# A change to a kernel

A Trainium2 kernel in raw Bass. Each change is traced through the code before it is run; then its result is given, and at the end why.

## The inputs

From the reference program:

~~~python
D_MODEL = 1024
BATCH = 1
SEQ = 256
DEPTH = 1
DEC_BATCH = 8
DEC_SEQ = 16
PAST_LEN = 128
CHUNK = 64
D_RNN = D_MODEL
N_LRU_BLOCKS = 16
LRU_BLOCK = D_RNN // N_LRU_BLOCKS
CONV_WIDTH = 4
LRU_C = 8.0
MLP_CHUNK = 128
N_MLP_GROUPS = 4
MLP_GROUP_DIM = D_MODEL // 8
D_MLP = N_MLP_GROUPS * MLP_GROUP_DIM
SPLITS = (D_RNN, 2 * D_RNN, 2 * D_RNN + D_MLP, 2 * D_RNN + 2 * D_MLP, 2 * D_RNN + 2 * D_MLP + D_MODEL)
N_IN = 2 * D_RNN + 2 * D_MLP + 2 * D_MODEL
N_EXPERTS = 32
TOP_K = 4
D_EXPERT = D_MODEL
SWIGLU_LIMIT = 7.0
SWIGLU_ALPHA = 1.702
MOE_BLOCK = 128
RMS_EPS = 1e-6
LN_EPS = 1e-5
kernel_name = "hawk_gmlp_moe_streaming_step"
_drawn_inputs = setup_inputs
def setup_inputs(seed: int = 0) -> dict:
    key = jax.random.key(seed)
    ks = iter(jax.random.split(key, 40))
    def nrm(shape, scale):
        return jax.random.normal(next(ks), shape, jnp.float32) * scale
    u_a = jax.random.uniform(next(ks), (DEPTH, D_RNN), jnp.float32, minval=0.9, maxval=0.999)
    return {
        "x_prompt": nrm((BATCH, SEQ, D_MODEL), 1.0),
        "x_sample": nrm((DEC_BATCH, DEC_SEQ, D_MODEL), 1.0),
        "state_conv": nrm((DEPTH, DEC_BATCH, CONV_WIDTH - 1, D_RNN), 1.0),
        "state_h": nrm((DEPTH, DEC_BATCH, D_RNN), 0.5),
        "norm1_g": 1.0 + nrm((DEPTH, D_MODEL), 0.02),
        "w_in": nrm((DEPTH, D_MODEL, N_IN), D_MODEL ** -0.5),
        "conv_w": nrm((DEPTH, CONV_WIDTH, D_RNN), CONV_WIDTH ** -0.5),
        "conv_b": nrm((DEPTH, D_RNN), 0.01),
        "w_rg": nrm((DEPTH, N_LRU_BLOCKS, LRU_BLOCK, LRU_BLOCK), LRU_BLOCK ** -0.5),
        "b_rg": nrm((DEPTH, D_RNN), 0.01),
        "w_ig": nrm((DEPTH, N_LRU_BLOCKS, LRU_BLOCK, LRU_BLOCK), LRU_BLOCK ** -0.5),
        "b_ig": nrm((DEPTH, D_RNN), 0.01),
        "lru_lambda": jnp.log(u_a) - jnp.log1p(-u_a),
        "ln_v_g": 1.0 + nrm((DEPTH, D_MLP), 0.02),
        "ln_v_b": nrm((DEPTH, D_MLP), 0.01),
        "w_s": nrm((DEPTH, N_MLP_GROUPS, MLP_CHUNK, MLP_CHUNK), MLP_CHUNK ** -0.5),
        "b_s": 1.0 + nrm((DEPTH, N_MLP_GROUPS, MLP_CHUNK), 0.1),
        "w_proj_a": nrm((DEPTH, D_RNN, D_MODEL), D_RNN ** -0.5),
        "w_proj_b": nrm((DEPTH, D_MLP, D_MODEL), D_MLP ** -0.5),
        "w_out": nrm((DEPTH, D_MODEL, D_MODEL), D_MODEL ** -0.5),
        "norm2_g": 1.0 + nrm((DEPTH, D_MODEL), 0.02),
        "w_router": nrm((DEPTH, D_MODEL, N_EXPERTS), D_MODEL ** -0.5),
        "b_router": nrm((DEPTH, N_EXPERTS), 0.01),
        "w_gate_up": nrm((DEPTH, N_EXPERTS, D_MODEL, 2 * D_EXPERT), D_MODEL ** -0.5),
        "b_gate_up": nrm((DEPTH, N_EXPERTS, 2 * D_EXPERT), 0.01),
        "w_down": nrm((DEPTH, N_EXPERTS, D_EXPERT, D_MODEL), D_EXPERT ** -0.5),
        "b_down": nrm((DEPTH, N_EXPERTS, D_MODEL), 0.01),
        "final_norm_g": 1.0 + nrm((D_MODEL,), 0.02),
    }
def setup_inputs(seed=0):
    import zlib
    import numpy as np
    out = dict(_drawn_inputs(seed))
    spreads = {}
    factors = {'b_rg': 23.801,
     'b_ig': 15.854,
     'ln_v_g': 2.831,
     'ln_v_b': 4.607,
     'b_gate_up': 8.0,
     'b_down': 8.0,
     'final_norm_g': 9.685}
    for name, (base, spread) in spreads.items():
        noise = np.random.default_rng([zlib.crc32(name.encode()), seed]).standard_normal(out[name].shape)
        drawn = base * np.exp(spread * noise) if base else spread * noise
        out[name] = __import__('jax').numpy.asarray(drawn.astype(out[name].dtype))
    for name, factor in factors.items():
        out[name] = (out[name] * factor).astype(out[name].dtype)
    return out
~~~

## The kernel

This version passes the check below. Parts that the changes do not touch are left out, as marked.

~~~python
from contextlib import ExitStack
import concourse.bass as bass
from concourse import mybir
ALU = mybir.AluOpType
ACT = mybir.ActivationFunctionType
F32 = mybir.dt.float32
F32R = mybir.dt.float32r
BF16 = mybir.dt.bfloat16
I32 = mybir.dt.int32
U32 = mybir.dt.uint32
AX_X = mybir.AxisListType.X
P = 128
D = 1024
CB = D // P
# ... lines 15 to 17 left out
TT = T // P
# ... lines 19 to 26 left out
RMS_EPS, LN_EPS = 1e-6, 1e-5
KB = 4
UC = 512
MIX_RING = 2
MIX_SPLIT = 3
SLOTS = 64
RING_AT = (65536, 73728, 81920, 90112, 155648, 163840, 49152, 57344, 0, 8192, 16384, 24576, 32768, 40960, 139264, 147456)
RINGS = len(RING_AT)
# ... lines 35 to 39 left out
WO_U = PA_U + 4
MIX_U = WO_U + 4
EXP_U = 12
WIDE_RANKS, SOLO_RANK, HALF_RANK = ((2, NE - 1), (3, NE - 2)), 4, NE - 3
PAIR_RANKS = [(r, r + 1) for r in range(5, HALF_RANK - 1, 2)]
PAIR, SOLO, HALF, WIDE = ((64, 0), (64, 1)), ((128, 0),), ((64, 0), (64, 0)), ((96, 0), (32, 1))
UNITS = ([((0, 1), PAIR)] + [(r, PAIR) for r in PAIR_RANKS[0:3]] + [(r, WIDE) for r in WIDE_RANKS] + [(r, PAIR) for r in PAIR_RANKS[3:5]]
         + [((SOLO_RANK,), SOLO)] + [(r, PAIR) for r in PAIR_RANKS[5:10]] + [((HALF_RANK,), HALF)] + [(r, PAIR) for r in PAIR_RANKS[10:12]])
NU = len(UNITS)
# ... lines 49 to 52 left out
LOADS = [EXP_U * sum(len(r) for r, _ in UNITS[:i_]) for i_ in range(NU + 1)]
# ... lines 54 to 57 left out
TABLE_ROWS = {1: (0, 5), 2: (10, 15), 3: (20,)}
LAST_ORDER = ((0, 0), (1, 0), (2, 0), (0, 1), (1, 1), (2, 1))
OVER_GROUP = 8
OVER_GROUPS = -(-(T * TOPK // (SLOTS + 1)) // OVER_GROUP)
OVER_N = OVER_GROUP * OVER_GROUPS + 1
COMBINE_BANKS = (4, 6, 4)
def landings(place):
    if place % 2 == 0:
        return place // RINGS + 1
    return sum(1 for f in FINE for q in range(PLACES[f], min(PLACES[f + 1], place + 1)) if q >= 0 and q % RINGS == place % RINGS)
def strips(shape):
    w = NE if shape is WIDE else SLOTS
    owner = [x for width, x in shape for _ in range(width // w)]
    return [(w * i, w, x) for i, x in enumerate(owner)]
# ... lines 72 to 82 left out
):
    base = (nc.sbuf_base + 31) // 32 * 32
    with ExitStack() as ctx:
        def at(name, offset, shape, dt=F32):
            return nc.alloc_sbuf_tensor_at(name, shape, dt, offset=base + offset)
        def sem(name):
            return ctx.enter_context(nc.semaphore(name))
        split = at("split", 0, [P, MIX_SPLIT, 2, KB, UC], F32R)
# ... lines 91 to 93 left out
        wexp = [w[:, 2 * D * i:2 * D * i + 2 * D] for w in wtwo for i in range(2)]
# ... lines 95 to 106 left out
        xt = at("xt", 102400, [P, CB, P])
# ... lines 108 to 115 left out
        act_t = at("act_t", 176128, [P, CB, P])
        gate_a = at("gate_a", 151552, [P, CB, T])
        xs = at("xs", 151552, [P, TT, D])
        scale = at("scale", 139264, [P, TT, P])
# ... lines 120 to 136 left out
        pick = at("pick", 186880, [P, TT, P])
# ... lines 138 to 149 left out
        fnb = at("fnb", 205824, [P, D])
        rows = at("rows", 209920, [ROWS, P])
        ident = at("ident", 210432, [P, P])
# ... lines 153 to 163 left out
        ones_b = at("ones_b", 101504, [P, P], BF16)
        onehot = at("onehot", 101760, [P, NE])
        zero_b = at("zero_b", 98944, [P, UC], BF16)
# ... lines 167 to 186 left out
        groups = at("groups", 189184, [1, OVER_GROUPS])
        group_n = at("group_n", 189216, [1, 1])
        over_v = at("over_v", 188416, [1, 3 * NE])
# ... lines 190 to 195 stand in the diff
        rt = small[:, 192:256]
        n2c = small[:, 256:264]
        n2p = small[:, 264:272]
        ps = ctx.enter_context(nc.psum_tensor("ps", [P, 8, 512], F32))
        x_loaded, rows_loaded = [sem(f"x_loaded{t}") for t in range(TT)], sem("rows_loaded")
        state_loaded, lruw_loaded, ws_loaded, ln_loaded = sem("state_loaded"), sem("lruw_loaded"), sem("ws_loaded"), sem("ln_loaded")
        late_loaded, y_loaded, bias_loaded = sem("late_loaded"), sem("y_loaded"), sem("bias_loaded")
# ... lines 203 to 209 stand in the diff
        zeroed = sem("zeroed")
        squared, rstd_in, rstd_out, scale_ready = sem("squared"), sem("rstd_in"), sem("rstd_out"), sem("scale_ready")
# ... lines 212 to 238 left out
        gathered, xt_ready, tg_ready, pick_tg_ready, out_ready, combined, y_added, gcol_ready = (
            sem("gathered"), sem("xt_ready"), sem("tg_ready"), sem("pick_tg_ready"), sem("out_ready"), sem("combined"),
            sem("y_added"), sem("gcol_ready"))
        wexp_used, gu_mm, clipped, up_clipped, silu_done, act_ready, act_turned, act_t_high, act_t_low = (
# ... lines 243 to 249 stand in the diff
        sq3, r3_in, r3_out, out_final, stored = (
            sem("sq3"), sem("r3_in"), sem("r3_out"), [sem(f"out_final{t}") for t in range(TT)], sem("stored"))
        def halves(w):
# ... lines 253 to 271 left out
        def exp_two(e, m):
            if m < CB // 2:
                return wgu_two[bass.ds(e, 1), m].rearrange("o p n -> (o p) n")
            return wdn_two[bass.ds(e, 1), m - CB // 2].rearrange("o p n -> (o p) n")
# ... lines 276 to 283 left out
        def _(sp):
# ... lines 285 to 339 left out
            def load_pass(unit, later, ids, ring, last=False):
                for n in range(0, EXP_U * len(ids), 2):
                    m, x, slot = n // 2 // len(ids), n // 2 % len(ids), (unit + n) % RINGS
                    sp.wait_ge(wexp_used, later + (unit + n - ring(n) + 2))
                    if last and m == CB // 2 - 1:
                        sp.dma_start(wexp[slot][:], exp_two(ids[x], m)[:, 0:2 * D]).then_inc(exp_landed[slot], 16)
                        if x == len(ids) - 1:
                            for z in range(len(ids)):
                                sp.dma_start(wexp[slot + 1 - 2 * (x - z)][:], exp_two(ids[z], m)[:, 2 * D:4 * D]).then_inc(last_gate_up, 16)
                        continue
                    if last and m == EXP_U // 2 - 1:
                        sp.dma_start(wexp[slot][:], exp_two(ids[x], m)[:, 0:2 * D]).then_inc(exp_landed[slot], 16)
                        continue
                    sp.dma_start(wtwo[slot // 2][:], exp_two(ids[x], m)).then_inc(exp_landed[slot], 16)
# ... lines 354 to 367 left out
            for it in range(OVER_AT + 1, LAST):
                if it in FINE:
                    load_fine(LOADS[it], PLACES[it], later, ranked(it))
                else:
# ... lines 372 to 381 stand in the diff
            for c in range(2):
                sp.wait_ge(out_final[2], c + 1)
                sp.dma_start(y_sample.rearrange("b s d -> (b s) d")[:, UC * c:UC * c + UC], y[:, 2, UC * c:UC * c + UC]).then_inc(stored, 16)
            sp.wait_ge(stored, 9 * 16)
        @block.gpsimd
        def _(pool):
            step = [0]
            def link(ins):
                step[0] += 1
                ins.then_inc(pool_step, 1)
                pool.wait_ge(pool_step, step[0])
            link(pool.memset(ident[:], 0.0))
            pool.affine_select(out=ident[:], in_=ident[:], compare_op=ALU.not_equal, fill=1.0, base=0,
                               pattern=[[-1, P]], channel_multiplier=1).then_inc(const_ready, 1)
            pool.memset(lruw[:], 0.0).then_inc(zeroed, 1)
            pool.memset(ws_raw[:, 1], 0.0).then_inc(zeroed, 1)
            pool.memset(xpad[:, :, 0:CW - 1], 0.0).then_inc(const_ready, 1)
# ... lines 399 to 449 left out
            def picks(it, shape):
                pool.wait_ge(column_ready, it)
                pool.sem_inc(column_seen, 1)
                for t in range(TT):
                    s0 = 0
# ... lines 455 to 477 left out
            def prepare(it, unit):
                ranks, shape = UNITS[unit]
                ids = [pool.value_load(order_i[0:1, r:r + 1], min_val=0, max_val=NE - 1) for r in ranks]
# ... lines 481 to 507 left out
        def _(act):
# ... lines 509 to 589 left out
            def square(k, t):
# ... lines 591 to 594 left out
                act.activation(squares[:, UC * (n % 2):UC * (n % 2) + UC], y[:, t, UC * k:UC * k + UC], ACT.Square,
                               accum_out=rt[:, 48 + n:49 + n]).then_inc(sq2, 1)
            def evacuate_turned(k, t):
                act.wait_ge(y_turned, TT * k + t + 1)
                act.activation(yt[:, 4 * k:4 * k + 4, t * P:(t + 1) * P],
                               ps[:, 4 + t, :].rearrange("p (c t) -> p c t", t=P), ACT.Copy).then_inc(yt_ready, 1)
            def normalise(t):
                act.activation(xn2[:, t, :], y[:, t, :], ACT.Copy, scale=rt[:, 8 + t:9 + t]).then_inc(xn2_ready, 1)
# ... lines 603 to 608 left out
            square(1, 1)
            act.wait_ge(r2_in, 1)
            act.activation(rt[:, 8:10], rt[:, 4:6], ACT.Sqrt).then_inc(r2_out, 1)
            evacuate_turned(1, 1)
            act.wait_ge(quarters_mm, 1)
            act.activation(logits_q[:], ps[:, 3, 0:T], ACT.Copy).then_inc(quarters_ready, 1)
            act.wait_ge(unit_used, MIX_U)
            act.wait_ge(r2_out, 1)
            normalise(0)
            square(1, 2)
            normalise(1)
            act.wait_ge(r2_in, 2)
            act.activation(rt[:, 10:11], rt[:, 6:7], ACT.Sqrt).then_inc(r2_out, 1)
            act.wait_ge(r2_out, 2)
            normalise(2)
            act.preload_act_table(ACT.Exp)
            act.wait_ge(top_ready, TT)
# ... lines 626 to 628 left out
            def evacuate_tokens(it, halves_, gain):
                for k in halves_:
                    act.wait_ge(gathered, it * 2 + (k + 1))
                    for c in range(4):
# ... lines 633 to 648 stand in the diff
                    for c in range(2):
                        act.wait_ge(last_mm, c + 1)
                        act.activation(out_h[:, UC * c:UC * c + UC], ps[:, 6 + c, :], ACT.Copy, scale=gate_now[:, 0:1]).then_inc(last_high, 1)
                    return
                act.wait_ge(wexp_used, used + EXP_U * loads)
                act.activation(out_h[:], ps[:, 6:8, :].rearrange("p a b -> p (a b)"), ACT.Copy, scale=gate_now[:, 0:1]).then_inc(out_high, 1)
            act.wait_ge(stored, 5 * 16)
            act.wait_ge(n2p_loaded, 16)
            act.wait_ge(gathered, 2)
# ... lines 658 to 674 left out
            for i, (t, c) in enumerate(LAST_ORDER):
# ... lines 676 to 678 left out
                if n >= 2:
                    act.wait_ge(sq3, n - 1)
                act.activation(squares3[:, n % 2], ps[:, 2 * t + c, :], ACT.Square,
                               accum_out=rt[:, 32 + TT * c + t:33 + TT * c + t]).then_inc(sq3, 1)
# ... lines 683 to 688 stand in the diff
            def link(ins):
                step[0] += 1
                ins.then_inc(dve_step, 1)
                dve.wait_ge(dve_step, step[0])
            def low(n):
                dve.wait_ge(high_done, n + 1)
                dve.tensor_tensor(split_l[:, n % MIX_SPLIT], raw[:, n % MIX_RING],
                                  split_h[:, n % MIX_SPLIT].bitcast(F32), ALU.subtract).then_inc(low_done, 1)
            def token_scale(t):
                dve.wait_ge(rstd_out, t + 1)
                dve.tensor_scalar(scale[:, t, :], ident[:], st8[:, 8 + t:9 + t], None, ALU.mult).then_inc(scale_ready, 1)
            dve.wait_ge(const_ready, 1)
            for t in range(TT):
# ... lines 702 to 705 left out
                if t == 1:
                    dve.wait_ge(rows_turned, 1)
                    link(dve.tensor_copy(cols[:], ps[:, 7, T:T + N2_R]))
                    dve.tensor_copy(n2c, ps[:, 7, T + N2_R:T + ROWS]).then_inc(rows_copied, 1)
            def low_part(j):
                dve.wait_ge(high_done, 1)
                dve.tensor_tensor(split_l[:, 0, j], raw[:, 0, j], split_h[:, 0, j].bitcast(F32),
                                  ALU.subtract).then_inc(low_first if j < KB - 1 else low_done, 1)
# ... lines 714 to 742 left out
            def lru(hf):
                cs = slice(4 * hf, 4 * hf + 4)
# ... lines 745 to 764 left out
            def lru_split(hf):
                cs = slice(4 * hf, 4 * hf + 4)
# ... lines 767 to 863 left out
            def add_mix(k, t):
                wait_part(dve, wo_mm, TT, k, t, WO_U + 2 * k + 1)
                dve.tensor_tensor(y[:, t, UC * k:UC * k + UC], y[:, t, UC * k:UC * k + UC], ps[:, 4 * (1 - k) + t, :],
                                  ALU.add).then_inc(y_ready, 1)
            def mean_square(ts, squared_parts, done):
# ... lines 869 to 872 left out
                dve.reciprocal(rt[:, 4 + n:4 + m], rt[:, 4 + n:4 + m]).then_inc(r2_in, 1)
            def top_four(t):
                dve.wait_ge(r2_out, 1 if t < 2 else 2)
                dve.wait_ge(logits_mm, t + 1)
                link(dve.scalar_tensor_tensor(out=lg[:, t], in0=ps[:, LOGIT_BANKS[t], 0:NE], scalar=rt[:, 8 + t:9 + t], in1=brb[:],
                                              op0=ALU.mult, op1=ALU.add))
                link(dve.max(mx[:, t, :], lg[:, t, :]))
                link(dve.memset(mx[:, t, TOPK:8], 3.0e38))
                link(dve.match_replace(lgr[:, t], mx[:, t, :], lg[:, t], -3.0e38))
                dve.tensor_tensor(mask[:, t], lg[:, t], lgr[:, t], ALU.not_equal).then_inc(mask_ready, 1)
                dve.tensor_scalar(rt[:, 16 + t:17 + t], mx[:, t, 0:1], -1.0, None, ALU.mult).then_inc(top_ready, 1)
# ... lines 884 to 891 left out
            dve.tensor_tensor(wr[:], wr[:], n2c.unsqueeze(2).broadcast_to([P, CB, NE]), ALU.mult).then_inc(wr_ready, 1)
            dve.wait_ge(late_loaded, 4 * 16)
            link(dve.tensor_copy(bdn_hl[:], bdn[:]))
            link(dve.tensor_tensor(bdn_hl[NE:2 * NE, :], bdn[NE:2 * NE, :], bdn_hl[NE:2 * NE, :].bitcast(F32), ALU.subtract))
            add_mix(1, 0)
            add_mix(1, 1)
            mean_square(slice(0, 2), TT + 2, 1)
            top_four(0)
            top_four(1)
            add_mix(1, 2)
            def positions(t):
                dve.wait_ge(pos_mm, t + 1)
                dve.wait_ge(mask_ready, t + 1)
                link(dve.scalar_tensor_tensor(out=pos_q[:, t], in0=mask[:, t], scalar=FAR, in1=ps[:, POS_BANKS[t], P:P + NE],
                                              op0=ALU.mult, op1=ALU.add))
                return dve.tensor_tensor(pick[:, t].rearrange("p (x s) -> p x s", x=2), iota_p[:, 0:SLOTS].unsqueeze(1).broadcast_to([P, 2, SLOTS]),
                                         pos_q[:, t, 0:2].unsqueeze(2).broadcast_to([P, 2, SLOTS]), ALU.is_equal)
            dve.wait_ge(const_ready, 6)
            positions(0).then_inc(pick_early, 1)
            positions(1).then_inc(pick_early, 1)
            for half in range(2):
                dve.wait_ge(y_turned, 2 * TT)
                dve.tensor_copy(yt[:, 4 + 2 * half:6 + 2 * half, 2 * P:3 * P],
                                ps[:, 6, 256 * half:256 * half + 256].rearrange("p (c t) -> p c t", t=P)).then_inc(yt_ready, 1)
            mean_square(slice(2, 3), 2 * TT, 2)
            top_four(2)
            positions(2).then_inc(pick_ready, 1)
            dve.wait_ge(stored, 5 * 16)
            dve.wait_ge(gathered, 1)
            for c in range(4):
                i_ = dve.tensor_scalar(xt[:, c, :], ps[:, 2, c * P:(c + 1) * P], n2c[:, c:c + 1], None, ALU.mult)
            i_.then_inc(xt_first, 1)
            dve.wait_ge(pos_mm, TT + 1)
            dve.tensor_copy(cnt[:], ps[:, COUNT_BANK, P:P + NE])
            dve.wait_ge(top_exp, 1)
            link(dve.tensor_tensor(ex[:], ex[:], mask[:], ALU.mult))
            link(dve.tensor_reduce(rt[:, 20:20 + TT], ex[:], AX_X, ALU.add))
            link(dve.reciprocal(rt[:, 24:24 + TT], rt[:, 20:20 + TT]))
            link(dve.tensor_tensor(gat[:], ex[:], rt[:, 24:24 + TT].unsqueeze(2).broadcast_to([P, TT, NE]), ALU.mult))
            dve.tensor_scalar(gtab[:, :, :, 0], gat[:], 1.0 / ALPHA, None, ALU.mult).then_inc(gtab_ready, 1)
            dve.tensor_copy(gat3[:], gat[:].unsqueeze(2).broadcast_to([P, TT, 3, NE])).then_inc(gat3_ready, 1)
            def token_gates(it, split, first=False):
# ... lines 934 to 940 left out
                dve.tensor_copy(tg[split:P, 0:1], ps[split:P, b, 2:3]).then_inc(tg_ready, 1)
# ... lines 942 to 946 left out
            dve.tensor_tensor(gat_t[2 * NE:3 * NE, :], ps[2 * NE:3 * NE, 6, 0:T], gat_t[2 * NE:3 * NE, :].bitcast(F32),
                              ALU.subtract).then_inc(gat_ready, 1)
# ... lines 949 to 996 left out
            def add_to_tokens(it, t):
                dve.wait_ge(combined, it * TT + (t + 1))
                b = COMBINE_BANKS[t]
                dve.tensor_tensor(y[:, t, :], y[:, t, :], ps[:, b:b + 2, :].rearrange("p a b -> p (a b)"), ALU.add).then_inc(y_added, 1)
# ... lines 1001 to 1006 stand in the diff
                for j in range(1 if half else 2):
                    if j == 0 and not half:
# ... lines 1009 to 1012 left out
                    dve.tensor_scalar(u1[:, j], ps[:, 2 + j, :], LIMIT, -LIMIT, ALU.min, ALU.max).then_inc(up_clipped, n)
                    dve.wait_ge(up_clipped, it * 2 + (j + 1))
                    dve.wait_ge(silu_done, it * 2 + (j + 1))
                    dve.scalar_tensor_tensor(out=u1[:, j], in0=u1[:, j], scalar=1.0, in1=g1[:, j],
                                             op0=ALU.add, op1=ALU.mult).then_inc(act_ready, n)
                dve.wait_ge(act_turned, it * 2 + 2)
                if half:
                    dve.nop().then_inc(act_t_low, 1)
                else:
                    dve.tensor_copy(act_t[:, 4:8, :].rearrange("p c s -> p (c s)"), ps[:, 1, :]).then_inc(act_t_low, 1)
# ... lines 1023 to 1025 left out
                if not split:
                    dve.wait_ge(gate_ready, it + 1)
                    for c in range(2):
                        dve.wait_ge(last_high, c + 1)
                        dve.scalar_tensor_tensor(out=out_l[:, UC * c:UC * c + UC], in0=ps[:, 6 + c, :], scalar=gate_now[:, 0:1],
                                                 in1=out_h[:, UC * c:UC * c + UC].bitcast(F32), op0=ALU.mult, op1=ALU.subtract).then_inc(last_low, 1)
# ... lines 1032 to 1035 left out
                dve.scalar_tensor_tensor(out=out_l[:], in0=ps[:, 6:8, :].rearrange("p a b -> p (a b)"), scalar=gate_now[:, 0:1],
                                         in1=out_h[:].bitcast(F32), op0=ALU.mult, op1=ALU.subtract).then_inc(out_ready, 1)
# ... lines 1038 to 1042 left out
            with dve.Fori(0, OVER_GROUPS) as a:
                with dve.If(a < groups_on):
                    for b in range(OVER_GROUP):
                        experts_pass(a * OVER_GROUP + (OVER_AT + b), a * (OVER_GROUP * EXP_U) + (LOADS[OVER_AT] + b * EXP_U), 1, split_of(OVER_AT))
                dve.nop()
            for it in range(OVER_AT, NU):
# ... lines 1049 to 1072 stand in the diff
        @block.tensor
        def _(pe):
            def three(out, a_h, a_l, b_h, b_l, start, stop):
# ... lines 1076 to 1078 left out
            pe.wait_ge(const_ready, 1)
# ... lines 1080 to 1087 left out
            pe.transpose(ps[:, 7, T:T + ROWS], rows[:], ident[0:ROWS, 0:ROWS]).then_inc(rows_turned, 1)
# ... lines 1089 to 1166 left out
            pe.wait_ge(const_ready, 4)
# ... lines 1168 to 1188 left out
            def mix_tokens(k, h, t, js=range(KB)):
                n = WO_U + 2 * k + h
                pe.wait_ge(low_done, n + 1)
                pe.wait_ge(mrg_ready, 4 * (h + 1))
                for j in js:
                    ts_ = slice(t * P, (t + 1) * P)
                    i_ = three(ps[:, 4 * (1 - k) + t, :], mrg_h[:, KB * h + j, ts_], mrg_l[:, KB * h + j, ts_],
                               split_h[:, n % MIX_SPLIT, j, :], split_l[:, n % MIX_SPLIT, j, :],
                               h == 0 and j == 0, h == 1 and j == KB - 1)
                if js[-1] == KB - 1:
                    if t == TT - 1:
                        i_.then_inc(unit_used, 1)
                    elif h:
                        i_.then_inc(wo_mm, 1)
            def turn_tokens(k, t):
# ... lines 1204 to 1230 left out
            mix_tokens(1, 1, 1)
            turn_tokens(1, 0)
            mix_tokens(1, 0, 2, range(0, 2))
            turn_tokens(1, 1)
            mix_tokens(1, 0, 2, range(2, 4))
            pe.wait_ge(yt_ready, TT + 2)
            router_strips(1, 2).then_inc(quarters_mm, 1)
            mix_tokens(1, 1, 2, range(0, 2))
            pe.wait_ge(quarters_ready, 1)
            pe.wait_ge(const_ready, 5)
            for t in range(TT):
                i_ = pe.matmul(ps[:, LOGIT_BANKS[t], 0:NE], logits_q[:, t * P:(t + 1) * P], onehot[:], start=True, stop=t < 2)
                if t < 2:
                    i_.then_inc(logits_mm, 1)
            mix_tokens(1, 1, 2, range(2, 4))
            def count_before(s_):
                pe.wait_ge(mask_ready, s_ + 1)
                for t in range(s_, TT):
                    i_ = pe.matmul(ps[:, POS_BANKS[t], P:P + NE], tri[:] if s_ == t else ones_b[:], mask[:, s_, :], start=s_ == 0, stop=s_ == t)
                    if t == s_:
                        i_.then_inc(pos_mm, 1)
            def first_tokens(t, cs):
                pe.wait_ge(xn2_ready, t + 1)
                if t < 2:
                    pe.wait_ge(pick_early, t + 1)
                else:
                    pe.wait_ge(pick_ready, 1)
                for c in cs:
                    i_ = pe.matmul(ps[:, 2 + c // 4, c % 4 * P:(c % 4 + 1) * P], xn2[:, t, c * P:(c + 1) * P], pick[:, t],
                                   start=False, stop=t == TT - 1 and c % 4 == 3)
                    if t == TT - 1 and c % 4 == 3:
                        i_.then_inc(gathered, 1)
            count_before(0)
            count_before(1)
            turn_tokens(1, 2)
            pe.wait_ge(const_ready, 6)
            for b in (2, 3):
                pe.matmul(ps[:, b, :], ones_b[:], zero_b[:], start=True, stop=False)
            first_tokens(0, range(0, 3))
            for c in range(4):
                if c % 2 == 0:
                    pe.wait_ge(yt_ready, TT + 3 + c // 2)
                i_ = pe.matmul(ps[:, LOGIT_BANKS[2], 0:NE], yt[:, 4 + c, 2 * P:3 * P], wr[:, 4 + c, :], start=False, stop=c == 3)
            i_.then_inc(logits_mm, 1)
            first_tokens(0, range(3, 8))
            first_tokens(1, range(0, 1))
            count_before(2)
            first_tokens(1, range(1, 8))
            first_tokens(2, range(0, 8))
            for t in range(TT):
                i_ = pe.matmul(ps[:, COUNT_BANK, P:P + NE], ones_b[:], mask[:, t, :], start=t == 0, stop=t == TT - 1)
            i_.then_inc(pos_mm, 1)
            def gather(it, fine):
                pe.wait_ge(pick_ready, it + 1)
                for c in range(CB):
                    for t in range(TT):
                        if fine:
                            rows_ = xn2[:, t, c * P:(c + 1) * P]
# ... lines 1289 to 1291 left out
                    if c % 4 == 3:
                        i_.then_inc(gathered, 1)
# ... lines 1294 to 1309 left out
            def add_up(it, first, tiles):
                if first:
                    pe.wait_ge(gat_ready, 1)
                else:
                    pe.wait_ge(out_ready, it)
                    pe.wait_ge(pick_tg_ready, it)
                    pe.wait_ge(y_added, it * TT)
                for t in tiles:
                    if t == 2:
                        pe.wait_ge(y_added, it * TT + 1)
# ... lines 1320 to 1323 left out
            def turn(it, j, fine, n=1):
                pe.wait_ge(act_ready, it * 2 + (j + 1))
                for c in range(4):
                    if fine:
                        rows_ = u1[:, j, 2 * P * (c // 2):2 * P * (c // 2 + 1)].rearrange("p (q k) -> p k q", k=2)[:, c % 2, :]
                    else:
                        rows_ = u1[:, j].rearrange("p (q k) -> p k q", k=4)[:, c, :]
# ... lines 1331 to 1337 stand in the diff
                def landed(k):
                    for x in range(experts):
                        slot, count = place(k, x) % RINGS, 16 * landings(place(k, x))
                        pe.wait_ge(exp_landed[slot], later * 16 + count if later is not None and slot in OVER_SLOTS else count)
                half = shape is HALF
                if first:
                    pe.wait_ge(xt_first, 1)
# ... lines 1345 to 1358 stand in the diff
                            at_ = UC * (b + n) if half else UC * b
                            i_ = pe.matmul(ps[s0:s0 + w, b, :], xt[:, k, s0:s0 + w],
                                           wexp[place(k, x) % RINGS][:, at_:at_ + UC], start=k == 0, stop=k == CB - 1)
                            if k == CB - 1 and b == 2 and (n == 0 if half else n == len(strips(shape)) - 1):
# ... lines 1363 to 1369 stand in the diff
                        for b in (0, 2) if half else range(4):
                            if half:
                                pe.matmul(ps[:, b, :], sel[:], bias_hl[:, UC * b:UC * b + UC], start=False, stop=False)
                                i_ = pe.matmul(ps[:, b, :], sel_up[:], bias_hl[:, UC * b + UC:UC * b + 2 * UC], start=False, stop=False)
# ... lines 1374 to 1382 left out
                    if k == 1:
                        add_up(it, first, (0, 1))
                    if k == 3:
                        add_up(it, first, (2,))
# ... lines 1387 to 1430 stand in the diff
                    elif m % 2 == 1 and not last:
                        i_.then_inc(wexp_used, 2 * experts)
            for it in range(OVER_AT):
                experts_pass(it, LOADS[it], None, len(UNITS[it][0]), UNITS[it][1], it == 0, False, it in FINE, it + 1 in FINE)
# ... lines 1435 to 1445 left out
            pe.wait_ge(y_added, done * TT)
            for t, c in LAST_ORDER:
# ... lines 1448 to 1450 left out
                pe.matmul(o, pick_tg[:, t * P:(t + 1) * P], out_l[:, UC * c:UC * c + UC], start=False, stop=True).then_inc(last_combined, 1)
# ... lines 1452 to 1467 left out
    for i, (shape, dtype) in enumerate(_OUTS):
# ... lines 1469 to 1473 left out
~~~

## The check

Each version is built for the chip and then run in the instruction-level simulator with its race detector on. The run must end, and the outputs must be finite and agree with the reference within bounds. A version can fail by a data race, a semaphore race, a deadlock, NaN or inf, wrong values, a read of memory that it has not written, or a refusal by the build. The simulator fills memory that was never written with NaN and refuses most reads of bytes that still belong to an earlier tile.

## Change 1, to the kernel above

~~~diff
--- before.py
+++ after.py
@@ -190,6 +190,9 @@
         xn2 = at("xn2", 126976, [P, TT, D])
         squares = at("squares", 201728, [P, D])
         squares3 = at("squares3", 126976, [P, 2, UC])
+        y_h = at("y_h", 126976, [P, TT, D], F32R)
+        y_l = at("y_l", 189440, [P, TT, D], F32R)
+        ident_r = at("ident_r", 186880, [P, P], F32R)
         lam8 = small[:, 128:152]
         bn = small[:, 152:170].rearrange("p (t k) -> p t k", k=6)
         bnm = small[:, 170:176].rearrange("p (t k) -> p t k", k=2)
@@ -203,7 +206,7 @@
         fnb_loaded, n2p_loaded = sem("fnb_loaded"), sem("n2p_loaded")
         mix_landed = [sem(f"mix_landed{i}") for i in range(MIX_RING)]
         exp_landed = [sem(f"exp_landed{i}") for i in range(RINGS)]
-        last_landed = [[sem(f"last_landed{k}{x}") for x in range(2)] for k in range(2)]
+        last_landed = [[sem(f"last_landed{c}{x}") for x in range(2)] for c in range(2)]
         last_gate_up = sem("last_gate_up")
         high_done, low_done, unit_used = sem("high_done"), sem("low_done"), sem("unit_used")
         const_ready, pool_step, dve_step = sem("const_ready"), sem("pool_step"), sem("dve_step")
@@ -243,7 +246,7 @@
             sem("wexp_used"), sem("gu_mm"), sem("clipped"), sem("up_clipped"), sem("silu_done"), sem("act_ready"),
             sem("act_turned"), sem("act_t_high"), sem("act_t_low"))
         out_high, gate_ready = sem("out_high"), sem("gate_ready")
-        r3_mean = sem("r3_mean")
+        y_split, gained = sem("y_split"), sem("gained")
         pick_early, xt_first, gates_first = sem("pick_early"), sem("xt_first"), sem("gates_first")
         last_mm, last_high, last_low, last_combined = (
             sem("last_mm"), sem("last_high"), sem("last_low"), sem("last_combined"))
@@ -372,10 +375,10 @@
                     load_pass(LOADS[it], later, ranked(it), lambda n: RINGS)
             ids = ranked(LAST)
             load_pass(LOADS[LAST], later, ids, lambda n: RINGS, True)
-            for k in range(2):
+            for c in range(2):
                 for x in range(len(ids)):
-                    sp.dma_start(wexp[(LOADS[NU] - 2 * len(ids) + 2 * x + 1) % RINGS][:, D * k:D * k + D],
-                                 exp_two(ids[x], EXP_U // 2 - 1)[:, D * (2 + k):D * (3 + k)]).then_inc(last_landed[k][x], 16)
+                    sp.dma_start(wexp[(LOADS[NU] - 2 * len(ids) + 2 * x + 1) % RINGS].rearrange("p (k n) -> p k n", n=D)[:, :, UC * c:UC * c + UC],
+                                 exp_two(ids[x], EXP_U // 2 - 1).rearrange("p (k n) -> p k n", n=D)[:, 2:4, UC * c:UC * c + UC]).then_inc(last_landed[c][x], 16)
             for t in range(2):
                 sp.wait_ge(out_final[t], 1)
                 sp.dma_start(y_prompt[:, t * P:(t + 1) * P, :].rearrange("o p d -> (o p) d"), y[:, t, :]).then_inc(stored, 16)
@@ -633,16 +636,22 @@
                         i_ = act.activation(xt[:, 4 * k + c, :], ps[:, 4 + k, c * P:(c + 1) * P], ACT.Copy, scale=gain[:, 4 * k + c:4 * k + c + 1])
                     i_.then_inc(xt_ready, 1)
             def experts_pass(it, used, loads, last, half=False, gain=n2p):
-                for j in range(1 if half else 2):
+                def activate(j):
                     act.wait_ge(clipped, it * 2 + (j + 1))
                     act.activation(g1[:, j], g1[:, j], ACT.Silu, scale=ALPHA).then_inc(silu_done, 2 if half else 1)
+                def keep_turned():
+                    act.wait_ge(act_turned, it * 2 + 1)
+                    act.activation(act_t[:, 0:4, :].rearrange("p c s -> p (c s)"), ps[:, 0, :], ACT.Copy).then_inc(act_t_high, 1)
+                activate(0)
                 if last:
+                    keep_turned()
+                    activate(1)
                     act.preload_act_table(ACT.Sqrt)
                 else:
+                    if not half:
+                        activate(1)
                     evacuate_tokens(it + 1, (0,), gain)
-                act.wait_ge(act_turned, it * 2 + 1)
-                act.activation(act_t[:, 0:4, :].rearrange("p c s -> p (c s)"), ps[:, 0, :], ACT.Copy).then_inc(act_t_high, 1)
-                if not last:
+                    keep_turned()
                     evacuate_tokens(it + 1, (1,), gain)
                 act.wait_ge(gate_ready, it + 1)
                 if last:
@@ -683,6 +692,9 @@
                 n += 1
             act.wait_ge(r3_in, 1)
             act.activation(rt[:, 40:40 + TT], rt[:, 44:44 + TT], ACT.Sqrt).then_inc(r3_out, 1)
+            act.wait_ge(gained, 2)
+            act.wait_ge(r3_out, 1)
+            act.activation(y[:, 0, :], y[:, 0, :], ACT.Copy, scale=rt[:, 40:41]).then_inc(out_final[0], 1)
         @block.vector
         def _(dve):
             step = [0]
@@ -1001,6 +1013,12 @@
             def experts_pass(it, used, loads, split, table_rows=(), half=False):
                 for t in range(TT):
                     add_to_tokens(it, t)
+                    if not split:
+                        dve.wait_ge(y_added, it * TT + (t + 1))
+                        if t == 0:
+                            link(dve.tensor_copy(ident_r[:], ident[:]))
+                        link(dve.tensor_copy(y_h[:, t], y[:, t]))
+                        dve.tensor_tensor(y_l[:, t], y[:, t], y_h[:, t].bitcast(F32), ALU.subtract).then_inc(y_split, 1)
                 for row in table_rows:
                     over_tables(row)
                 n = 2 if half else 1
@@ -1049,24 +1067,28 @@
                 experts_pass(groups_on * OVER_GROUP + it, groups_on * (OVER_GROUP * EXP_U) + LOADS[it], len(UNITS[it][0]),
                              split_of(it + 1) if it < LAST else None, half=UNITS[it][1] is HALF)
             dve.wait_ge(y_added, (groups_on * OVER_GROUP + LAST) * TT + TT)
+            def summed(t):
+                return ps[:, 2 * t:2 * t + 2, :].rearrange("p a b -> p (a b)")
             def gain(t, cs):
-                dve.scalar_tensor_tensor(out=y[:, t, cs], in0=ps[:, 2 * t:2 * t + 2, :].rearrange("p a b -> p (a b)")[:, cs],
-                                         scalar=rt[:, 40 + t:41 + t], in1=fnb[:, cs], op0=ALU.mult, op1=ALU.mult).then_inc(out_final[t], 1)
+                dve.scalar_tensor_tensor(out=y[:, t, cs], in0=summed(t)[:, cs], scalar=rt[:, 40 + t:41 + t], in1=fnb[:, cs],
+                                         op0=ALU.mult, op1=ALU.mult).then_inc(out_final[t], 1)
+            def gain_early(c):
+                dve.wait_ge(sq3, 1 + 2 * c)
+                dve.tensor_tensor(y[:, 0, UC * c:UC * c + UC], ps[:, c, :], fnb[:, UC * c:UC * c + UC], ALU.mult).then_inc(gained, 1)
+            dve.wait_ge(fnb_loaded, 16)
             for c in range(2):
                 dve.wait_ge(last_combined, TT * c + TT)
                 i_ = dve.bn_stats(bn[:, c, :], ps[:, 4 + c, :])
-            link(i_)
+                gain_early(c)
+            dve.wait_ge(sq3, 4)
+            dve.tensor_tensor(rt[:, 44:46], rt[:, 32:34], rt[:, 32 + TT:34 + TT], ALU.add)
             link(dve.bn_aggr(bnm[:, 0, :], bn[:, 0:2, :].rearrange("p t k -> p (t k)")))
-            link(dve.scalar_tensor_tensor(out=rt[:, 46:47], in0=bnm[:, 0, 0:1], scalar=bnm[:, 0, 0:1], in1=bnm[:, 0, 1:2],
-                                          op0=ALU.mult, op1=ALU.add))
-            dve.tensor_scalar(rt[:, 46:47], rt[:, 46:47], RMS_EPS, None, ALU.add)
-            dve.wait_ge(sq3, 4)
-            link(dve.tensor_tensor(rt[:, 44:46], rt[:, 32:34], rt[:, 32 + TT:34 + TT], ALU.add))
+            dve.scalar_tensor_tensor(out=rt[:, 46:47], in0=bnm[:, 0, 0:1], scalar=bnm[:, 0, 0:1], in1=bnm[:, 0, 1:2],
+                                     op0=ALU.mult, op1=ALU.add)
             link(dve.tensor_scalar(rt[:, 44:46], rt[:, 44:46], 1.0 / D, RMS_EPS, ALU.mult, ALU.add))
+            link(dve.tensor_scalar(rt[:, 46:47], rt[:, 46:47], RMS_EPS, None, ALU.add))
             dve.reciprocal(rt[:, 44:44 + TT], rt[:, 44:44 + TT]).then_inc(r3_in, 1)
-            dve.wait_ge(fnb_loaded, 16)
             dve.wait_ge(r3_out, 1)
-            gain(0, slice(0, D))
             gain(1, slice(0, D))
             for c in range(2):
                 gain(2, slice(UC * c, UC * c + UC))
@@ -1331,7 +1353,9 @@
                     i_ = pe.transpose(ps[:, j, c * P:(c + 1) * P], rows_, ident[:])
                 i_.then_inc(act_turned, n)
             def keep_tokens(t, c):
-                pe.matmul(ps[:, 2 * t + c, :], ident[:], y[:, t, UC * c:UC * c + UC], start=True, stop=False)
+                pe.wait_ge(y_split, t + 1)
+                for part in (y_h, y_l):
+                    pe.matmul(ps[:, 2 * t + c, :], ident_r[:], part[:, t, UC * c:UC * c + UC], start=part is y_h, stop=False)
             def experts_pass(it, unit, later, experts, shape, first, last, fine=False, fine_next=False):
                 def place(k, x):
                     return unit + experts * k + x if fine else unit + 2 * (experts * (k // 2) + x) + k % 2
@@ -1345,14 +1369,17 @@
                 else:
                     pe.wait_ge(tg_ready, it + 1)
                     pe.wait_ge(xt_ready, it * 2 + 2)
-                for k in range(CB):
+                steps = [(k, (0, 2) if half else (0, 2, 1, 3)) for k in range(CB)]
+                if last:
+                    steps[CB - 2:] = [(k, bs) for bs in ((0, 2), (1, 3)) for k in (CB - 2, CB - 1)]
+                for k, bs in steps:
                     if fine or k % 2 == 0:
                         landed(k)
                     if last and k == CB - 1:
                         pe.wait_ge(last_gate_up, 16 * experts)
                     if first and k == 4:
                         pe.wait_ge(xt_ready, 2)
-                    for b in (0, 2) if half else (0, 2, 1, 3):
+                    for b in bs:
                         if first and k == 0 and b == 3:
                             pe.wait_ge(xt_ready, 2)
                         for n, (s0, w, x) in enumerate(strips(shape)):
@@ -1363,7 +1390,7 @@
                                 i_.then_inc(gu_mm, 1)
                     if fine:
                         i_.then_inc(wexp_used, experts)
-                    elif k % 2 == 1:
+                    elif k % 2 == 1 and bs[-1] in (2 * half, 3):
                         i_.then_inc(wexp_used, 2 * experts)
                     if k == 0:
                         pe.wait_ge(sel_ready, it + 1)
@@ -1387,44 +1414,47 @@
                 if not last:
                     pe.wait_ge(y_added, it * TT + TT)
                     gather(it + 1, fine_next)
+                turn(it, 0, fine, 2 if half else 1)
                 if last:
-                    pe.wait_ge(y_added, it * TT + TT)
                     keep_tokens(2, 0)
                     keep_tokens(2, 1)
-                turn(it, 0, fine, 2 if half else 1)
-                if last:
-                    pe.wait_ge(up_clipped, it * 2 + 2)
-                    keep_tokens(1, 0)
-                if not half:
-                    turn(it, 1, fine)
-                if last:
-                    keep_tokens(1, 1)
                 if not last:
+                    if not half:
+                        turn(it, 1, fine)
                     token_gates(it + 1)
+                    pe.wait_ge(act_t_low, it + 1)
                 pe.wait_ge(act_t_high, it + 1)
-                pe.wait_ge(act_t_low, it + 1)
                 if half:
                     pe.matmul(ps[SLOTS:P, 6, :], ones_b[:, 0:SLOTS], zero_b[:], start=True, stop=True)
                     pe.matmul(ps[0:SLOTS, 7, :], ones_b[:, 0:SLOTS], zero_b[:], start=True, stop=True)
                 for m in range(CB // 2):
                     if fine or m % 2 == 0:
                         landed(CB + m)
-                    for kk in range(2):
+                    if last and m == CB // 2 // 2:
+                        pe.wait_ge(act_t_low, it + 1)
+                    last_one = last and m == CB // 2 - 1
+                    for kk, c in [(kk, c) for c in range(2) for kk in range(2)] if last_one else [(kk, c) for kk in range(2) for c in range(2)]:
                         k = 2 * m + kk
-                        if last and m == CB // 2 - 1:
+                        if last_one:
                             for x in range(experts):
-                                pe.wait_ge(last_landed[kk][x], 16)
-                        for c in range(2):
-                            for n, (s0, w, x) in enumerate(strips(shape)):
-                                if half and n != c:
-                                    continue
-                                act_ = act_t[:, k % 4, SLOTS * (k // 4):SLOTS * (k // 4) + SLOTS] if half else act_t[:, k, s0:s0 + w]
-                                i_ = pe.matmul(ps[s0:s0 + w, 6 + c, :], act_, wexp[place(CB + m, x) % RINGS][:, D * kk + UC * c:D * kk + UC * c + UC],
-                                               start=k == 0, stop=k == CB - 1)
-                            if last and k == CB - 1:
-                                i_.then_inc(last_mm, 1)
+                                pe.wait_ge(last_landed[c][x], 16)
+                        for n, (s0, w, x) in enumerate(strips(shape)):
+                            if half and n != c:
+                                continue
+                            act_ = act_t[:, k % 4, SLOTS * (k // 4):SLOTS * (k // 4) + SLOTS] if half else act_t[:, k, s0:s0 + w]
+                            i_ = pe.matmul(ps[s0:s0 + w, 6 + c, :], act_, wexp[place(CB + m, x) % RINGS][:, D * kk + UC * c:D * kk + UC * c + UC],
+                                           start=k == 0, stop=k == CB - 1)
+                        if last_one and kk == 1:
+                            i_.then_inc(last_mm, 1)
+                        if last and m == 0 and kk == 0 and c == 1:
+                            turn(it, 1, fine)
                     if last and m == 0:
+                        pe.wait_ge(up_clipped, it * 2 + 2)
+                        keep_tokens(1, 0)
+                        keep_tokens(1, 1)
+                    if last and m == 1:
                         keep_tokens(0, 0)
+                        pe.wait_ge(act_t_low, it + 1)
                         keep_tokens(0, 1)
                     if fine:
                         i_.then_inc(wexp_used, experts)
~~~

### Trace

1. The diff in order.
   - New SBUF names: `y_h` (126976, 12288 bytes, over `xn2` and `squares3`), `y_l` (189440..201728), `ident_r` (186880..187392, over `pick[:,0]`).
   - `last_landed` is indexed by column half. Semaphore `r3_mean` goes; `y_split` and `gained` come.
   - SP splits the final down-projection DMAs by column half.
   - ACT reorders Silu and the `act_t` copy in the last pass, and at the end scales `y[:,0]`.
   - DVE splits `y` into `y_h`/`y_l` in the last pass and rewrites the final norm with `gain_early`.
   - PE changes: `keep_tokens` uses two F32R matmuls. The last gate/up steps are reordered, as are the last turns, keeps and down matmuls.

2. Final DMAs. For two experts, `LOADS[NU] - 4 + 2x + 1` is unit + 21 + 2x. PE uses `place(11,x)` = unit + 2(10+x) + 1, the same. Source columns `[:, 2:4, UC*c:...]` of four D-wide rows go to both rows of the slot, as before. Slot reuse: the load with n=22 has waited for `wexp_used` unit + 8, so places unit+4..7 are consumed. PE waits `last_landed[c][x]` before each (kk, c). Closed.

3. Gate/up steps with `last`: k=0..5 full, then (6,(0,2)), (7,(0,2)), (6,(1,3)), (7,(1,3)). `gu_mm` rises at k=7, b=2, when banks 0 and 2 are complete. Does `wexp_used` rise twice at k=7? For a full-width pass `bs[-1] in (0, 3)`: the tuple (0,2) ends in 2, so no; (1,3) ends in 3, so yes. For HALF, `2 * half` is 2 and `bs` ends in 2, so yes. Counts stay the same. `last_gate_up` is awaited before the first k=7 read. `add_up` sits at k=1 and 3, which are not repeated.

4. ACT/DVE/PE cycle in the last pass? ACT does `activate(0)`, then waits `act_turned` it*2+1. PE's `turn(it,0)` needs `act_ready` it*2+1, which needs only the first Silu. DVE's j=1 then needs the second Silu, which follows ACT's copy. PE needs `act_t_high`, runs m=0, kk=0, and calls `turn(it,1)` waiting `act_ready` it*2+2. DVE then copies bank 1 and raises `act_t_low`, awaited after `keep_tokens(0,0)` and before k=4. No wait depends on itself. Non-last ACT order is the old order.

5. PSUM banks.
   - Keeps for t=2 write banks 4 and 5 after `y_split` 3, which follows DVE's reads through `y_added`.
   - Banks 6 and 7 were read for t=1, before the same wait.
   - Keeps for t=1 write banks 2 and 3 after `up_clipped` it*2+2.
   - Bank 0 follows `act_t_high`, since ACT read it.
   - Bank 1 follows `act_t_low`.
   - `start=part is y_h` sets the bits once and `y_l` accumulates. Different banks keep `turn` from clearing the accumulation of banks 6 and 7.

6. Final down tile: c outer, kk inner; `last_mm` rises at kk=1 for c=0 and then c=1. Two increments, each after its k=6 and k=7. Good. High `act_t` chunks are k=0..3, low ones k=4..7; the wait at m=2 precedes k=4.

7. New SBUF writes. `xn2` and `pick` were last read by PE in `gather(LAST)` and `token_gates`, in the previous pass. DVE's first write follows `combined` of the last pass, which PE raises later in its order. `squares3` covers `y_h[:,0]`; PE reads that before the `last_combined` matmuls, but ACT's wait is in lines left out. Who owns 189440..201728 is also left out; its size equals TT*D floats and it ends exactly at `squares`. `ident_r` and `y_h` writes are linked before `y_split`, and PE waits 3 before its first use. The operand pair is F32R on both sides.

8. End of ACT. `gained` 2 orders `y[:,0]`, and `r3_out` 1 is awaited before `rt[:, 40:41]` is read. `out_final[0]` rises once, matching SP's wait. `gain_early(0)` waits `sq3` 1, the square of (0,0); `gain_early(1)` waits 3, the square of (0,1). Neither bank is shared with ACT or PE at that time.

9. DVE tail, same-engine dependencies. Before, `link(i_)` followed the second `bn_stats`: its completion was awaited before `bn_aggr`. Now the order is:
   - `bn_stats(bn[:,0])`, `gain_early(0)`, `bn_stats(bn[:,1])`, `gain_early(1)`;
   - `dve.wait_ge(sq3, 4)`, an unlinked `tensor_tensor` on `rt`, then `link(dve.bn_aggr(...bn[:, 0:2, :]...))`.

   Which wait covers the write of `bn[:,1]`? `gained` is raised by DVE but only ACT waits on it. ACT's `sq3` increments follow `last_combined` and earlier `sq3`, neither of which depends on `bn_stats`; ACT's wait on `gained` comes after all the squares. `dve_step` is not touched between. So no semaphore orders either `bn_stats` before `bn_aggr`.

10. Does queue order serve instead? The Trainium skill's VectorE page says the DRAIN does not make a same-engine read-after-write safe and that a semaphore is needed. It also reports that one intervening DVE op removed the staleness on silicon, and here two intervene, so values would likely be right. A race detector that asks for a semaphore edge still finds none.

11. Remaining `rt` chain. The `tensor_tensor` on 44:46 is covered by the linked `bn_aggr` before its reader. The `scalar_tensor_tensor` on 46 is covered by the linked `tensor_scalar` on 44:46. `reciprocal` follows a link. Each of these has a later linked instruction between write and read; only `bn` lacks one.

12. Weighing. The reordered banks, counts and DMAs hold in the printed lines. The fault found is the dropped `link(i_)`: `bn_aggr` reads `bn` with no wait on `bn_stats`, the same on every schedule. The doubt is whether the detector counts two intervening Vector instructions as order; the hidden owner of `y_l`'s bytes is a lesser doubt. The forecast is a data race on `bn`.

Verdict before the run: it fails with a data race (chance of passing: 37 in 100).

### Result

The version failed with a data race.

~~~text
RaceCondition: Single-core race (core 0)
READ(small_120) without proper synchronization with prior op WRITE(small_120) which is DVE instruction #640, but this READ is only synchronized with DVE instructions through #639.
Prior Instruction I-6994 : DVE BNStats wait:S[last_combined]>=3 out=[dt.float32@small_120_set+152:[[320, 128], [1, 6]]] in=[dt.float32@ps_set+2048:[[4096, 128], [1, 512]]] 
Current Instruction I-7003 : DVE BNStatsAggregate out=[dt.float32@small_120_set+170:[[320, 128], [1, 2]]] in=[dt.float32@small_120_set+152:[[320, 128], [1, 12]]]  update:S[dve_step]++1
~~~

## Trying a fix

Step 9 found this fault. DVE #640 is the `BNStats` of c=0: `last_combined` 3, offset 2048, bank 4. I-7003 is the `bn_aggr`, synchronized only through #639. A repair owes DVE a completion wait; `gained` 2, raised after both `bn_stats`, keeps the new interleaving.

~~~diff
--- before.py
+++ after.py
@@ -1082,4 +1082,5 @@
                 gain_early(c)
             dve.wait_ge(sq3, 4)
+            dve.wait_ge(gained, 2)
             dve.tensor_tensor(rt[:, 44:46], rt[:, 32:34], rt[:, 32 + TT:34 + TT], ALU.add)
             link(dve.bn_aggr(bnm[:, 0, :], bn[:, 0:2, :].rearrange("p t k -> p (t k)")))
~~~

`gained` reaches 2 only when `gain_early(1)` completes, behind both `bn_stats` in the DVE queue, so `bn_aggr` is ordered after each write of `bn`. No count changes. Both increments come from instructions already issued before the wait, and `gain_early(1)` needs only `sq3` 3, so no cycle forms. The later `rt` chain has its links. What remains is a second fault behind this one, in the final ACT scaling or in the values; that looks unlikely. Chance of passing: 88 in 100.

The patched version passed the check.

The pass confirms that a DVE wait on `gained` 2 orders both `bn_stats` before `bn_aggr`; this cures the fault, though the patched version was not run on a chip. The wait also covers `gain_early(1)`, whose result `bn_aggr` does not need. The split of `y`, the reordered matmuls and the early gain all stay.

## Why change 1 failed

The deciding rule is on the Trainium skill's VectorE page: the DRAIN does not make a same-engine read-after-write safe. Before the change, `link(i_)` gave DVE its own completion wait behind both writes. In that page's trn2 measurements, one intervening DVE op removed the staleness. Here two ops separate the c=1 write from the read and four the c=0 write, so a chip would likely give right values.

The trace in hindsight. The forecast was right, and by the real cause: step 9 decided it. That step asked first about `bn[:,1]`; the message names the `bn[:,0]` write, which the step's conclusion also covers. Step 10's two intervening operations hold for the c=1 write. The result settles the doubt stated in step 12: the detector does not count intervening Vector instructions as order. Step 7 left open the owner of `y_l`'s bytes and ACT's wait before `squares3`. The patched version touches neither and passes, so the check found no fault in them.

To carry over. When a change to VectorE code removes a linked increment or puts other operations in its place, list every later DVE read of what that link covered and name the wait or explicit drain DVE itself performs; an increment that only another engine waits on serves only if DVE, before the read, waits on something that engine raises after that wait, directly or through a chain of further engines' waits.
